# A change to a kernel

A Trainium2 kernel in Tile for eight cores. Each change is traced through the code before it is run; then its result is given, and at the end why.

## The inputs

From the reference program:

~~~python
D_MODEL = 1024
BATCH = 1
SEQ = 512
DEPTH = 1
CHUNK = 64
ROPE_THETA = 10000.0
RMS_EPS = 1e-6
NEG_INF = -1e30
A_HEADS = 8
A_HEAD_DIM = 64
A_WIDTH = A_HEADS * A_HEAD_DIM
IDX_HEADS = 8
IDX_DIM = 64
IDX_ROPE_DIM = 32
TOPK_MAX = 256
SPARSE_Q_BLOCK = 32
B_HEADS = 8
B_NOPE_DIM = 64
B_ROPE_DIM = 32
B_QK_DIM = B_NOPE_DIM + B_ROPE_DIM
B_V_DIM = 64
B_WIDTH = B_HEADS * B_V_DIM
Q_LORA = 384
KV_LORA = 256
DENSE_Q_BLOCK = 128
D_MIX = A_WIDTH + B_WIDTH
IN_SPLITS = (A_WIDTH, A_WIDTH, A_WIDTH, A_WIDTH, IDX_HEADS * IDX_DIM, IDX_DIM, IDX_HEADS,
             Q_LORA, KV_LORA, B_ROPE_DIM, B_WIDTH)
D_IN = 4 * A_WIDTH + IDX_HEADS * IDX_DIM + IDX_DIM + IDX_HEADS + Q_LORA + KV_LORA + B_ROPE_DIM + B_WIDTH
kernel_name = "hybrid_dsa_mla_parallel_heads"
_drawn_inputs = setup_float32
def setup_float32(seed: int = 0) -> dict:
    key = jax.random.key(0)
    ks = jax.random.split(key, 12)
    f32 = jnp.float32
    def gain(k, n):
        return 1.0 + 0.02 * jax.random.normal(k, (DEPTH, n), f32)
    x = jax.random.normal(ks[0], (BATCH, SEQ, D_MODEL), f32)
    norm_gain = gain(ks[1], D_MODEL)
    w_in = jax.random.normal(ks[2], (DEPTH, D_MODEL, D_IN), f32) * D_MODEL ** -0.5
    a_q_norm = gain(ks[3], A_HEAD_DIM)
    a_k_norm = gain(ks[4], A_HEAD_DIM)
    b_q_latent_norm = gain(ks[5], Q_LORA)
    b_kv_latent_norm = gain(ks[6], KV_LORA)
    w_uq = jax.random.normal(ks[7], (DEPTH, Q_LORA, B_HEADS * B_QK_DIM), f32) * Q_LORA ** -0.5
    w_ukv = jax.random.normal(ks[8], (DEPTH, KV_LORA, B_HEADS * (B_NOPE_DIM + B_V_DIM)), f32) * KV_LORA ** -0.5
    b_q_norm = gain(ks[9], B_QK_DIM)
    b_k_norm = gain(ks[10], B_QK_DIM)
    w_out = jax.random.normal(ks[11], (DEPTH, D_MIX, D_MODEL), f32) * D_MIX ** -0.5
    return {"x": x, "norm_gain": norm_gain, "w_in": w_in, "a_q_norm": a_q_norm,
            "a_k_norm": a_k_norm, "b_q_latent_norm": b_q_latent_norm,
            "b_kv_latent_norm": b_kv_latent_norm, "w_uq": w_uq, "w_ukv": w_ukv,
            "b_q_norm": b_q_norm, "b_k_norm": b_k_norm, "w_out": w_out}
def setup_float32(seed=0):
    import zlib
    import numpy as np
    out = dict(_drawn_inputs(seed))
    spreads = {}
    factors = {'norm_gain': 6.317,
     'a_q_norm': 8.0,
     'a_k_norm': 8.0,
     'b_q_latent_norm': 8.0,
     'b_kv_latent_norm': 8.0,
     'b_q_norm': 8.0,
     'b_k_norm': 8.0}
    for name, (base, spread) in spreads.items():
        noise = np.random.default_rng([zlib.crc32(name.encode()), seed]).standard_normal(out[name].shape)
        drawn = base * np.exp(spread * noise) if base else spread * noise
        out[name] = __import__('jax').numpy.asarray(drawn.astype(out[name].dtype))
    for name, factor in factors.items():
        out[name] = (out[name] * factor).astype(out[name].dtype)
    return out
def setup_inputs():
    return {k: jnp.asarray(v).astype(jnp.bfloat16) for k, v in setup_float32(0).items()}
~~~

## The kernel

This version passes the check below. Parts that the changes do not touch are left out, as marked.

~~~python
import numpy as np
from concourse import mybir
import concourse.bass as bass
BF = mybir.dt.bfloat16
F16 = mybir.dt.float16
F32 = mybir.dt.float32
ACT = mybir.ActivationFunctionType
ALU = mybir.AluOpType
AX = mybir.AxisListType
NEG = -1e30
ITERS = 3
def input_shard_spec():
    a = ("core_a", "core_b", "hbm")
    return {"w_uq": (None, None, a), "w_ukv": (None, None, a),
            "b_q_latent_norm": (None, a), "b_kv_latent_norm": (None, a)}
def _rope_tables():
    pos = np.arange(512, dtype=np.float32)
    def cs(d):
        h = d // 2
        fr = np.power(np.float32(10000.0), -np.arange(h, dtype=np.float32) * 2.0 / d).astype(np.float32)
        ang = (pos[:, None] * fr[None, :]).astype(np.float32)
        return np.cos(ang), np.sin(ang)
    def lay(a):
        return a.reshape(4, 128, -1).transpose(1, 0, 2).reshape(128, -1)
    ca, sa = cs(64)
    cb, sb = cs(32)
    return lay(np.concatenate([ca, -sa, sa], 1)), lay(np.concatenate([cb, -sb, sb], 1))
def _tables():
# ... lines 29 to 44 left out
    NT = 4 + 4 * ITERS + 4 * (ITERS - 1) + 1 + 4 + 8
# ... lines 46 to 49 left out
    sg = np.array([1, 1, -1, -1.0])
# ... lines 51 to 77 left out
def kernel(tc, ins, outs):
# ... lines 79 to 84 left out
    def const(name, arr, dt=F32):
        npdt = {F32: np.float32, BF: ml_dtypes.bfloat16, F16: np.float16}[dt]
        return nc.inline_tensor(np.ascontiguousarray(arr.astype(npdt)), name=name)
# ... lines 88 to 92 left out
    sp, ac, dve, pe, pl = nc.sync, nc.scalar, nc.vector, nc.tensor, nc.gpsimd
    ac.preload_act_table_set("natural_log_exp_and_others")
    pid = sp.partition_id()
    pidp = pl.partition_id()
    wv = w_in.rearrange("(p k) c -> p k c", k=8)
    with (
        tc.sbuf_pool(name="sb", bufs=1) as sb,
        tc.tile_pool(name="pst", bufs=2, space=bass.MemoryType.PSUM) as pst,
        tc.tile_pool(name="psm", bufs=2, space=bass.MemoryType.PSUM) as psm,
        tc.tile_pool(name="psx", bufs=1, space=bass.MemoryType.PSUM) as psx,
        tc.tile_pool(name="pss", bufs=3, space=bass.MemoryType.PSUM) as pss,
        tc.sbuf_pool(name="wk", bufs=2) as wk,
        tc.sbuf_pool(name="wk4", bufs=4) as wk4,
    ):
        T = lambda name, shape, dt=F32: sb.tile(shape, dt, name=name)
        ev_q = [T(f"ev_q{j}", [128, 8, 16], F16) for j in range(3)]
        ev_c = T("ev_c", [100, 8, 512], F16)
        ev_s = T("ev_s", [16, 512], BF)
        ev_m = [T(f"ev_m{t}", [128, 128 * (t + 1)], BF) for t in range(1, 4)]
        ev_a = T("ev_a", [128, 4, 64], F16)
        ev_b = T("ev_b", [128, 4, 64], F16)
        ev_o = T("ev_o", [128, 8, 512], BF)
        pkt = T("pkt", [128, 780], BF)
        g8 = T("g8", [128, 8], BF)
        wi = T("wi", [128, 8, 136], BF)
        xs = T("xs", [128, 4, 1024], BF)
        pft = T("pft", [128, pf.shape[1]])
        sp.dma_start(out=pkt[:], in_=d_pk[:, :])
        ac.dma_start(out=wi[:, :, 64:136], in_=wv[:, :, 2560:2632])
        sp.dma_start(out=wi[:, :, 0:64], in_=wv[:, :, bass.ds(pid * 64 + 2048, 64)])
        ac.dma_start(out=g8[:], in_=ins["norm_gain"][0].rearrange("(p k) -> p k", k=8))
        for t in range(4):
            (ac if t < 2 else sp).dma_start(out=xs[:, t, :], in_=x[128 * t:128 * (t + 1), :])
        sp.dma_start(out=pft[:], in_=d_pf[:, :])
        wl = T("wl", [128, 8, 100], BF)
        pl.memset(wl[:, :, 48:64], 0.0)
        sp.dma_start(out=wl[:, :, 0:48], in_=wv[:, :, bass.ds(pid * 48 + 2632, 48)])
        sp.dma_start(out=wl[:, :, 64:96], in_=wv[:, :, bass.ds(pid * 32 + 3016, 32)])
        sp.dma_start(out=wl[:, :, 96:100], in_=wv[:, :, bass.ds(pid * 4 + 3272, 4)])
        gl = T("gl", [100, 1], BF)
        pl.memset(gl[:], 1.0)
        sp.dma_start(out=gl[0:48], in_=ins["b_q_latent_norm"][0].rearrange("(p o) -> p o", o=1))
        sp.dma_start(out=gl[64:96], in_=ins["b_kv_latent_norm"][0].rearrange("(p o) -> p o", o=1))
        wa = T("wa", [128, 8, 320], BF)
# ... lines 137 to 139 left out
        sp.dma_start(out=gA[:, 0:64], in_=ins["a_q_norm"][0:1, :].to_broadcast([128, 64]))
        sp.dma_start(out=gA[:, 64:128], in_=ins["a_k_norm"][0:1, :].to_broadcast([128, 64]))
        gB = T("gB", [128, 192], BF)
        sp.dma_start(out=gB[:, 0:96], in_=ins["b_q_norm"][0:1, :].to_broadcast([128, 96]))
        sp.dma_start(out=gB[:, 96:192], in_=ins["b_k_norm"][0:1, :].to_broadcast([128, 96]))
        tA = T("tA", [128, 4, 96])
        sp.dma_start(out=tA[:], in_=d_tabA.rearrange("p (t c) -> p t c", t=4))
        wc = T("wc", [48, 8, 96], BF)
        sp.dma_start(out=wc[:], in_=ins["w_uq"][0].rearrange("(r p) c -> p r c", r=8))
# ... lines 149 to 151 left out
        sp.dma_start(out=wkv[64:96, :, 0:64], in_=wuv[:, :, 0:64])
        sp.dma_start(out=wkv[64:96, :, 96:160], in_=wuv[:, :, 64:128])
        sp.dma_start(out=wkv[96:100, :, 64:96], in_=d_rid[:, :, :])
        cnt_ = T("cnt_", [96, 2, 512], BF)
        sp.dma_start(out=cnt_[:], in_=d_cn[:, :, :])
# ... lines 157 to 159 left out
        for hf in range(2):
# ... lines 161 to 163 left out
        pw = psx.tile([128, 512], F32, name="i")
# ... lines 165 to 179 left out
        tDf = pft[0:96, o:o + 1]
        tgt = pft[0:96, o + 1:o + 5]
        iot = pft[0:96, o + 5:o + 13]
        E = mybir.EngineType
        with tc.collective(
            replica_groups=[list(range(8))],
            shared_outs=[*[e[:] for e in ev_q], ev_c[:], ev_s[:], *[e[:] for e in ev_m], ev_a[:], ev_b[:], ev_o[:]],
            sems=7,
        ) as cc, tc.manual_schedule(engines={E.PE, E.Activation, E.DVE, E.Pool}):
            idf = T("idf", [128, 128], F16)
            wih = T("wih", [128, 8, 136], F16)
            wil = T("wil", [128, 8, 136], F16)
            wif = T("wif", [128, 2, 136])
            g32 = T("g32", [128, 8])
            xT = T("xT", [128, 8, 512], BF)
            ssx = T("ssx", [128, 4])
            r = T("r", [128, 4])
            qk = T("qk_i", [128, 4, 2, 64])
            hl = T("hl", [128, 4, 5, 64], F16)
            m1 = T("m1", [128, 4, 2, 32])
# ... lines 200 to 203 left out
            def warm(n, w=512):
                for _ in range(n):
                    pe.matmul(pw[:, 0:w], dum[:, 0:128], dum[:, 0:w], start=True, stop=True)
            def lnexp(dst, src, scale, eps=1e-6):
                shp = list(src.shape)
                v = wk.tile(shp, F32, name="rs_" + "x".join(map(str, shp)))
                dve.tensor_scalar(out=v[:], in0=src, scalar1=scale, scalar2=eps, op0=ALU.mult, op1=ALU.add)
                ac.activation(v[:], v[:], ACT.Ln)
                ac.activation(dst, v[:], ACT.Exp, scale=-0.5)
            def xtr(t):
                xk = xs[:, t, :].rearrange("p (q k) -> p k q", k=8)
                for half in range(2):
                    ps = pst.tile([128, 4, 128], BF, name="tr")
                    for k in range(4):
                        pe.transpose(ps[:, k, :], xk[:, 4 * half + k, :], idb)
                    dst = xT[:, 4 * half:4 * half + 4, 128 * t:128 * t + 128]
                    if half and t:
                        ac.copy(dst, ps[:])
                    else:
                        dve.tensor_copy(dst, ps[:])
            def sqx(t):
                junk = wk.tile([128, 1024], BF, name="junk")
                if t < 3:
                    ac.activation(junk[:], xs[:, t, :], ACT.Square, accum_out=ssx[:, t:t + 1])
                else:
                    dve.scalar_tensor_tensor(out=junk[:], in0=xs[:, t, :], scalar=1.0, in1=xs[:, t, :],
                                             op0=ALU.mult, op1=ALU.mult, accum_out=ssx[:, t:t + 1])
            psi_box = []
            def psi_mm(t):
                if not psi_box:
                    psi_box.append(psx.tile([128, 4, 128], F32, name="i"))
                psi = psi_box[0]
                for k in range(8):
                    for n, w in enumerate((wih, wil)):
                        pe.matmul(psi[:, t, :], xT[:, k, 128 * t:128 * t + 128], w[:, k, 0:128],
                                  start=(k == 0 and n == 0), stop=(k == 7 and n == 1))
            def half_r(t):
                lnexp(r[:, t - 1:t + 1], ssx[:, t - 1:t + 1], 1.0 / 1024)
            def half_rope(t, fill=(), mid=()):
                psi = psi_box[0]
                s2 = slice(t - 1, t + 1)
                for u in (t - 1, t):
                    ac.mul(qk[:, u].rearrange("p q d -> p (q d)"), psi[:, u, :], r[:, u:u + 1])
                qv = qk[:, s2, :, 0:32].rearrange("p t q (h d) -> p t q h d", h=2)
                m1v = m1[:, s2].rearrange("p t q (h d) -> p t q h d", h=2)
                cb = tB[:, s2, 0:16].unsqueeze(2).to_broadcast([128, 2, 2, 16])
                nsb = tB[:, s2, 16:32].unsqueeze(2).to_broadcast([128, 2, 2, 16])
                psb = tB[:, s2, 32:48].unsqueeze(2).to_broadcast([128, 2, 2, 16])
                for q in range(2):
                    dve.tensor_tensor(out=m1v[:, :, q], in0=qv[:, :, q], in1=cb, op=ALU.mult)
                dve.tensor_tensor(out=m2[:, s2, :, 0:16], in0=qk[:, s2, :, 16:32], in1=nsb, op=ALU.mult)
                dve.tensor_tensor(out=m2[:, s2, :, 16:32], in0=qk[:, s2, :, 0:16], in1=psb, op=ALU.mult)
                dve.tensor_tensor(out=qk[:, s2, :, 0:32], in0=m1[:, s2], in1=m2[:, s2], op=ALU.add)
                for f in fill:
                    f()
                ac.copy(hl[:, s2, 0, :], qk[:, s2, 0, :])
                ac.copy(hl[:, s2, 2:4, :], qk[:, s2, 1:2, :].to_broadcast([128, 2, 2, 64]))
                dve.tensor_tensor(out=hl[:, s2, 1:5:3, :], in0=qk[:, s2], in1=hl[:, s2, 0:4:3, :], op=ALU.subtract)
            def half_tr(t):
                psq = pst.tile([128, 2, 128], F16, name="tr")
                us = [u for u in (t - 1, t) if u > 0]
                for u in us:
                    pe.transpose(psq[:, u % 2, :], hl[:, u, 0:2, :].rearrange("p a b -> p (a b)"), idf[:])
                for u in us:
                    dve.tensor_copy(qs[:, u - 1].rearrange("p r (c i) -> p r c i", i=8),
                                    psq[:, u % 2, :].rearrange("p (c r i) -> p r c i", r=8, i=8))
                psk = pst.tile([128, 2, 2, 128], F16, name="tr")
                for u in (t - 1, t):
                    pe.transpose(psk[:, 0, u % 2, :], hl[:, u, 2:4, :].rearrange("p a b -> p (a b)"), idf[:])
                    pe.transpose(psk[0:64, 1, u % 2, :], hl[:, u, 4, :], idf[:])
                cs2 = slice(128 * (t - 1), 128 * (t + 1))
                dve.tensor_copy(kk[:, cs2], psk[:, 0].rearrange("p a b -> p (a b)"))
                dve.tensor_copy(klo[:, cs2], psk[0:64, 1].rearrange("p a b -> p (a b)"))
            wah = T("wah", [128, 8, 320], F16)
            wlh = T("wlh", [128, 8, 100], F16)
            gl32 = T("gl32", [100, 1])
            def wah_k(k, e):
                def f():
                    if e is dve:
                        dve.tensor_scalar(out=wah[:, k, :], in0=wa[:, k, :], scalar1=g32[:, k:k + 1], scalar2=None,
                                          op0=ALU.mult)
                    else:
                        ac.mul(wah[:, k, :], wa[:, k, :], g32[:, k:k + 1])
                return f
            pl.tensor_copy(idf[:], idb)
# ... lines 289 to 292 left out
            for k in range(8):
                if k < 3:
                    dve.tensor_scalar(out=wih[:, k, :], in0=wi[:, k, :], scalar1=g32[:, k:k + 1], scalar2=None, op0=ALU.mult)
                else:
                    ac.mul(wih[:, k, :], wi[:, k, :], g32[:, k:k + 1])
            pl.tensor_tensor(out=wif[:], in0=wi[:, 6:8], in1=g8[:, 6:8].unsqueeze(2).to_broadcast([128, 2, 136]), op=ALU.mult)
            pl.tensor_tensor(out=wil[:, 6:8], in0=wif[:], in1=wih[:, 6:8], op=ALU.subtract)
            for k in range(6):
                dve.scalar_tensor_tensor(out=wil[:, k, :], in0=wi[:, k, :], scalar=g32[:, k:k + 1],
                                         in1=wih[:, k, :], op0=ALU.mult, op1=ALU.subtract)
            pl.tensor_tensor(out=wlh[:], in0=wl[:], in1=g8[:].unsqueeze(2).to_broadcast([128, 8, 100]), op=ALU.mult)
            pl.tensor_copy(gl32[:], gl[:])
            xtr(1)
# ... lines 306 to 309 left out
            xtr(3)
            psi_mm(2)
            sqx(2)
            sqx(3)
            half_r(1)
            half_r(3)
            half_rope(1)
            psc = psm.tile([100, 512], F32, name="mm")
            def psc_mm(t):
                for k in range(8):
                    pe.matmul(psc[:, 128 * t:128 * t + 128], wlh[:, k, :], xT[:, k, 128 * t:128 * t + 128],
                              start=(k == 0), stop=(k == 7))
            psc_mm(0)
# ... lines 323 to 327 left out
            pl.tensor_copy(xo[:].rearrange("p k (c i) -> p k c i", i=8),
                           xT[:].rearrange("p k (c f) -> p k c f", f=64)[:, :, 2:8, bass.ds(pidp * 8, 8)])
            for k in range(4):
                pl.tensor_tensor(out=wah[:, k, :], in0=wa[:, k, :], in1=g8[:, k:k + 1].to_broadcast([128, 320]), op=ALU.mult)
            cs_ = T("cs", [100, 512], F16)
            csq = T("csq", [100, 512], BF)
            sqs = T("sqs", [2, 512], BF)
            half_rope(3, [lambda: ac.mul(cs_[:], psc[:], gl32[:]), lambda: half_tr(1)])
            ac.activation(csq[:], psc[:], ACT.Square)
            psw = psx.tile([8, 48], F32, name="i")
            for k in range(8):
                for n, w in enumerate((wih, wil)):
                    pe.matmul(psw[:], w[:, k, 128:136], xo[:, k, :], start=(k == 0 and n == 0), stop=(k == 7 and n == 1))
            pssq = psm.tile([2, 512], F32, name="mm")
            half_tr(3)
            pe.matmul(pssq[:], ind, csq[:], start=True, stop=True)
            wT = T("wT", [8, 48])
            ac.copy(wT[:], psw[:])
            ac.copy(sqs[:], pssq[:])
            for k in (4, 5):
                wah_k(k, ac)()
            for k in (6, 7):
                wah_k(k, dve)()
            ic = cc.remote_dma_broadcast_einops(ev_c[:], cs_[:], remote_sem=cc.sems[1], repeat="R p f -> S p R f")
            iq = 0
            for j in range(3):
                iq += cc.remote_dma_broadcast_einops(ev_q[j][:], qs[:, j], remote_sem=cc.sems[0],
                                                     rearrange="R p S f -> S p R f")
            isq = cc.remote_dma_broadcast_einops(ev_s[:], sqs[:], remote_sem=cc.sems[2], repeat="R p f -> S (R p) f")
            cc.wait_inc(cc.sems[0], iq, acquire=[e[:] for e in ev_q])
            cc.wait_inc(cc.sems[1], ic, acquire=[ev_c[:]])
            cc.wait_inc(cc.sems[2], isq, acquire=[ev_s[:]])
            pl.memset(wo[0:1, :, :, 0:1], 0.0)
            for b in (0, 1):
                for q in range(4):
                    sp.dma_start(out=wo[:, b, q, :], in_=wov[b, :, q, :, :])
            gA32 = T("gA32", [128, 2, 64])
            pl.tensor_scalar_mul(gA32[:, 0], gA[:, 0:64], 0.125)
            pl.tensor_copy(gA32[:, 1], gA[:, 64:128])
            gB32 = T("gB32", [128, 192])
            pl.tensor_scalar_mul(gB32[:, 0:96], gB[:, 0:96], float(96.0 ** -0.5))
            pl.tensor_copy(gB32[:, 96:192], gB[:, 96:192])
            pa = T("pa", [128, 4, 128])
            vg = T("vg", [128, 4, 192], F16)
            sqA = T("sqA", [128, 4, 128], BF)
            ssA = T("ssA", [128, 8])
            rA = T("rA", [128, 8])
            r2 = T("r2", [128, 4])
            vps = {}
            def pa_qk(t):
                if t == 0:
                    vps["qk"] = psm.tile([128, 4, 128], F32, name="mm")
                for k in range(8):
                    pe.matmul(vps["qk"][:, t, :], xT[:, k, 128 * t:128 * t + 128], wah[:, k, 0:128],
                              start=(k == 0), stop=(k == 7))
            def pa_vg(t):
                if t % 2 == 0:
                    vps["vg", t // 2] = psm.tile([128, 2, 192], F32, name="mm")
                for k in range(8):
                    pe.matmul(vps["vg", t // 2][:, t % 2, :], xT[:, k, 128 * t:128 * t + 128], wah[:, k, 128:320],
                              start=(k == 0), stop=(k == 7))
            def vg_ev(t):
                ac.mul(vg[:, t, :], vps["vg", t // 2][:, t % 2, :], r[:, t:t + 1])
            def a_gain():
                dve.tensor_tensor(out=pa[:], in0=vps["qk"][:],
                                  in1=gA32[:].rearrange("p q d -> p (q d)").unsqueeze(1).to_broadcast([128, 4, 128]),
                                  op=ALU.mult)
            def a_sq():
                ac.activation(sqA[:], vps["qk"][:], ACT.Square)
            def a_red():
                dve.tensor_reduce(out=ssA[:], in_=sqA[:].rearrange("p t (q d) -> p (t q) d", q=2), axis=AX.X, op=ALU.add)
                dve.tensor_tensor(out=ssA[:].rearrange("p (t q) -> p t q", q=2), in0=ssA[:].rearrange("p (t q) -> p t q", q=2),
                                  in1=r2[:].unsqueeze(2).to_broadcast([128, 4, 2]), op=ALU.mult)
                lnexp(rA[:], ssA[:], 1.0 / 64)
            def a_r():
                dve.tensor_tensor(out=rA[:].rearrange("p (t q) -> p t q", q=2), in0=rA[:].rearrange("p (t q) -> p t q", q=2),
                                  in1=r[:].unsqueeze(2).to_broadcast([128, 4, 2]), op=ALU.mult)
            psh = psx.tile([128, 48], F32, name="i")
            pe.matmul(psh[:], cH, wT[:], start=True, stop=True)
            wsel = T("wsel", [128, 3, 96])
            for d in range(2):
                dve.tensor_tensor(out=wsel[:, :, 48 * d:48 * d + 48], in0=psh[:].unsqueeze(1).to_broadcast([128, 3, 48]),
                                  in1=cE[:, :, 48 * d:48 * d + 48], op=ALU.mult)
            dve.tensor_tensor(out=r2[:], in0=r[:], in1=r[:], op=ALU.mult)
            rel = [T(f"rel{j}", [128, 512]) for j in range(3)]
            for j in (2, 1, 0):
                L = 128 * (j + 2)
                S = pss.tile([128, 512], F32, name="S")
                lq = ev_q[j][:].rearrange("p h q -> p (h q)")
                pe.matmul(S[:, 0:L], lq, kk[:, 0:L], start=True, stop=False)
                pe.matmul(S[:, 0:L], lq[0:64], klo[:, 0:L], start=False, stop=True)
                if j == 1:
                    dve.tensor_scalar_max(rel[j][:, 0:L], S[:, 0:L], 0.0)
                else:
                    ac.activation(rel[j][:, 0:L], S[:, 0:L], ACT.Relu)
            psc2 = psx.tile([96, 512], F32, name="i")
            for j in (2, 1, 0):
                L = 128 * (j + 2)
                pe.matmul(psc2[:, 0:L], wsel[:, j, :], rel[j][:, 0:L], start=(j == 2), stop=(j == 0))
            for t in range(4):
                pa_qk(t)
            junk2 = T("junk2", [96, 512], F16)
            SS = T("SS", [96, 1])
            rs = T("rs", [96, 1])
            s16 = T("s16", [96, 512], F16)
            sn = T("sn", [48, 512])
            jv = T("jv", [96, 2, 512], F16)
            ja = T("ja", [96, 2, 512], F16)
            ac.activation(junk2[:], psc2[:], ACT.Square, accum_out=SS[:])
            lnexp(rs[:], SS[:], 1.0 / 512, 1e-30)
            dve.scalar_tensor_tensor(out=s16[:], in0=psc2[:], scalar=rs[:], in1=cnt_[:, 0, :], op0=ALU.mult, op1=ALU.add)
            def sn_fin():
                ac.mul(sn[:], psc2[0:48, :], rs[0:48])
                pl.tensor_tensor(out=sn[:], in0=sn[:], in1=cnt_[0:48, 1, :], op=ALU.add)
            tt_box = [tt1]
            def search_a(k):
                tt = tt_box[0]
                cv = T(f"cv{k}", [96, 4])
                for u in range(2):
                    ac.activation(ja[:, u], s16[:], ACT.Sign, bias=tt[:, 2 + u:3 + u], accum_out=cv[:, 2 + u:3 + u])
                    dve.tensor_scalar(out=jv[:, u], in0=s16[:], scalar1=tt[:, u:u + 1], scalar2=None,
                                      op0=ALU.is_ge, op1=ALU.add, accum_out=cv[:, u:u + 1])
                pre = T(f"pre{k}", [96, 4])
                if k == ITERS - 1:
                    dve.tensor_tensor(out=pre[:, 0:1], in0=tt[:, 0:1], in1=tDf, op=ALU.add)
                else:
                    dve.tensor_tensor(out=pre[:], in0=tt, in1=tD[k], op=ALU.add)
                return cv, pre
            def search_b(k, cv, pre):
                nn = T(f"nn{k}", [96, 1], BF)
                jn = T(f"jn{k}", [96, 4])
                dve.scalar_tensor_tensor(out=jn[:], in0=cv[:], scalar=1.0, in1=tgt, op0=ALU.mult, op1=ALU.is_ge,
                                         accum_out=nn[:])
                pn = psx.tile([96, 1], F32, name="i")
                pe.matmul(pn[:], cP, nn[:], start=True, stop=True)
                nt = T(f"nt{k}", [96, 4])
                w = 1 if k == ITERS - 1 else 4
                dve.scalar_tensor_tensor(out=nt[:, 0:w], in0=stS[k][:, 0:w], scalar=pn[:], in1=pre[:, 0:w],
                                         op0=ALU.mult, op1=ALU.add)
                tt_box[0] = nt[:]
# ... lines 468 to 477 left out
            def a_mul():
                for q in range(2):
                    for h in range(2):
                        pl.tensor_tensor(out=a1[:, :, q, h], in0=pav[:, :, q, h], in1=tA[:, :, 0:32], op=ALU.mult)
                        pl.tensor_tensor(out=a2[:, :, q, h], in0=pav[:, :, q, 1 - h],
                                         in1=tA[:, :, 32 + 32 * h:64 + 32 * h], op=ALU.mult)
            def a_add():
                pl.tensor_tensor(out=a1[:], in0=a1[:], in1=a2[:], op=ALU.add)
            def a_scale():
                dve.tensor_tensor(out=qkh[:], in0=a1[:].rearrange("p t q h d -> p (t q) (h d)"),
                                  in1=rA[:].unsqueeze(2).to_broadcast([128, 8, 64]), op=ALU.mult)
            def a_tr(q):
                dst = (qTA, kTA)[q]
                ps = pst.tile([64, 512], F16, name="tr")
                for t in range(4):
                    pe.transpose(ps[:, 128 * t:128 * t + 128], qkh[:, 2 * t + q, :], idf[:])
                ac.copy(dst[:], ps[:])
# ... lines 495 to 508 left out
            def b_r():
                psr = pst.tile([128, 4, 2], F32, name="tr")
                for t in range(4):
                    pe.matmul(psr[:, t, :], ev_s[:, 128 * t:128 * t + 128], ind2, start=True, stop=True)
                dve.tensor_tensor(out=ml[:], in0=psr[:], in1=r2[:].unsqueeze(2).to_broadcast([128, 4, 2]), op=ALU.mult)
                lnexp(rl[:].rearrange("p a b -> p (a b)"), ml[:].rearrange("p a b -> p (a b)"), 1.0)
            def b_r2():
                dve.tensor_tensor(out=rl[:], in0=rl[:], in1=r[:].unsqueeze(2).to_broadcast([128, 4, 2]), op=ALU.mult)
                dve.tensor_tensor(out=rl2[:], in0=rl[:], in1=rl[:], op=ALU.mult)
            def b_mm():
                bps["q"] = pss.tile([128, 4, 96], F32, name="S")
                bps["k"] = pss.tile([128, 4, 96], F32, name="S")
                bps["v"] = pss.tile([128, 4, 64], F32, name="S")
                for t in range(4):
                    for R in range(8):
                        lk = ev_c[64:100, R, 128 * t:128 * t + 128]
                        pe.matmul(bps["k"][:, t, :], lk, wkv[64:100, R, 0:96], start=(R == 0), stop=(R == 7))
                        pe.matmul(bps["q"][:, t, :], ev_c[0:48, R, 128 * t:128 * t + 128], wc[:, R, :],
                                  start=(R == 0), stop=(R == 7))
                for t in range(4):
                    for R in range(8):
                        lk = ev_c[64:100, R, 128 * t:128 * t + 128]
                        pe.matmul(bps["v"][:, t, :], lk, wkv[64:100, R, 96:160], start=(R == 0), stop=(R == 7))
            def b_gain(q):
                g = gB32[:, 96 * q:96 * q + 96].unsqueeze(1).to_broadcast([128, 4, 96])
                dve.tensor_tensor(out=pb[:, :, q, :], in0=bps["qk"[q]][:], in1=g, op=ALU.mult)
            def b_sq(q):
                ac.activation(sqB[:, :, q, :], bps["qk"[q]][:], ACT.Square)
            def b_v():
                dve.tensor_tensor(out=vb[:], in0=bps["v"][:], in1=rl[:, :, 1:2].to_broadcast([128, 4, 64]), op=ALU.mult)
            def b_red():
                dve.tensor_reduce(out=ssB[:, :, 0:1], in_=sqB[:, :, 0, :].unsqueeze(2), axis=AX.X, op=ALU.add)
                dve.tensor_reduce(out=ssB[:, :, 1:2], in_=sqB[:, :, 1, 0:64].unsqueeze(2), axis=AX.X, op=ALU.add)
                dve.tensor_reduce(out=ssB[:, :, 2:3], in_=sqB[:, :, 1, 64:96].unsqueeze(2), axis=AX.X, op=ALU.add)
            def b_norm():
                dve.tensor_tensor(out=ssB[:, :, 0:2], in0=ssB[:, :, 0:2], in1=rl2[:], op=ALU.mult)
                dve.tensor_tensor(out=ssB[:, :, 2], in0=ssB[:, :, 2], in1=r2[:], op=ALU.mult)
                dve.tensor_tensor(out=ssB[:, :, 1], in0=ssB[:, :, 1], in1=ssB[:, :, 2], op=ALU.add)
                lnexp(fB[:, :, 0:2], ssB[:, :, 0:2], 1.0 / 96)
            def b_norm2():
                dve.tensor_tensor(out=fB[:, :, 2], in0=fB[:, :, 1], in1=r[:], op=ALU.mult)
                dve.tensor_tensor(out=fB[:, :, 0:2], in0=fB[:, :, 0:2], in1=rl[:], op=ALU.mult)
            pbr = pb[:, :, :, 64:96].rearrange("p t q (h d) -> p t q h d", h=2)
            def b_mul(q):
                for h in range(2):
                    pl.tensor_tensor(out=b1[:, :, q, h], in0=pbr[:, :, q, h], in1=tB[:, :, 0:16], op=ALU.mult)
                    pl.tensor_tensor(out=b2[:, :, q, h], in0=pbr[:, :, q, 1 - h],
                                     in1=tB[:, :, 16 + 16 * h:32 + 16 * h], op=ALU.mult)
            def b_add():
                pl.tensor_tensor(out=b1[:], in0=b1[:], in1=b2[:], op=ALU.add)
            def b_scale():
                dve.tensor_tensor(out=qkb[:, :, 0, 0:64], in0=pb[:, :, 0, 0:64],
                                  in1=fB[:, :, 0:1].to_broadcast([128, 4, 64]), op=ALU.mult)
                dve.tensor_tensor(out=qkb[:, :, 1, 0:64], in0=pb[:, :, 1, 0:64],
                                  in1=fB[:, :, 1:2].to_broadcast([128, 4, 64]), op=ALU.mult)
                dve.tensor_tensor(out=qkb[:, :, :, 64:96], in0=b1[:].rearrange("p t q h d -> p t q (h d)"),
                                  in1=fB[:, :, 0:3:2].unsqueeze(3).to_broadcast([128, 4, 2, 32]), op=ALU.mult)
            def b_tr(q):
                dst = (qTB, kTB)[q]
                ps = pst.tile([96, 512], F16, name="tr")
                for t in range(4):
                    pe.transpose(ps[:, 128 * t:128 * t + 128], qkb[:, t, q, :], idf[:])
                ac.copy(dst[:], ps[:])
            class Att:
                def __init__(self, t, qT, kT, v, mask, gate, mix, pool, name):
                    self.__dict__.update(t=t, qT=qT, kT=kT, v=v, mask=mask, gate=gate, mix=mix, pool=pool, name=name)
                def scores(self):
                    t, L = self.t, 128 * (self.t + 1)
                    self.S = self.pool.tile([128, 512], F32, name=self.name)
                    pe.matmul(self.S[:, 0:L], self.qT[:, 128 * t:128 * t + 128], self.kT[:, 0:L], start=True, stop=False)
                    if self.mask is None:
                        pe.matmul(self.S[:, L - 128:L], dmk[:, 0:128], dmk[:, 128:256], start=False, stop=True)
                def addmask(self):
                    pe.matmul(self.S[:, 0:128 * (self.t + 1)], idb, self.mask[:], start=False, stop=True)
                def soft(self):
                    L = 128 * (self.t + 1)
                    nm = wk4.tile([128, 1], F32, name="nm")
                    dve.tensor_reduce(out=nm[:], in_=self.S[:, 0:L], axis=AX.X, op=ALU.max, negate=True)
                    self.P = wk4.tile([128, 512], F16, name="P")
                    Z = wk4.tile([128, 1], F32, name="Z")
                    ac.activation(self.P[:, 0:L], self.S[:, 0:L], ACT.Exp, bias=nm[:], accum_out=Z[:])
                    self.Z = Z
                def pv(self):
                    t = self.t
                    pt = pst.tile([128, 4, 128], F16, name="tr")
                    for kb in range(t + 1):
                        pe.transpose(pt[:, kb, :], self.P[:, 128 * kb:128 * kb + 128], idf[:])
                    rz = wk4.tile([128, 1], F32, name="rz")
                    dve.reciprocal(rz[:], self.Z[:])
                    PT = wk.tile([128, 4, 128], F16, name="PT")
                    dve.tensor_copy(PT[:, 0:t + 1, :], pt[:, 0:t + 1, :])
                    po = psx.tile([128, 64], F32, name="i")
                    for kb in range(t + 1):
                        pe.matmul(po[:], PT[:, kb, :], self.v[:, kb, :], start=(kb == 0), stop=(kb == t))
                    dve.scalar_tensor_tensor(out=self.mix[:, t, :], in0=po[:], scalar=rz[:], in1=self.gate,
                                             op0=ALU.mult, op1=ALU.mult)
            def send_mix(mix, ev, sem):
                ps = pst.tile([64, 512], F16, name="tr")
                for t in range(4):
                    pe.transpose(ps[:, 128 * t:128 * t + 128], mix[:, t, :], idf[:])
                ms = wk.tile([64, 8, 64], F16, name="ms")
                dve.tensor_copy(ms[:].rearrange("p r t -> p (r t)"), ps[:])
                n = cc.remote_dma_broadcast_einops(ev[:], ms[:], remote_sem=sem,
                                                   rearrange="R (q f) S t -> S (R f) q t", sizes={"q": 4, "f": 16})
                cc.wait_inc(sem, n, acquire=[ev[:]])
            mixa = T("mixa", [128, 4, 64], F16)
            mixb = T("mixb", [128, 4, 64], F16)
            va = vg[:, :, 0:64]
            AB = [Att(t, qTB, kTB, vb, None, sg[:, t, 64:128], mixb, pss, "S") for t in range(4)]
            AA = [Att(t, qTA, kTA, va, None if t == 0 else ev_m[t - 1], sg[:, t, 0:64], mixa,
                      psm if t >= 2 else pss, "mm" if t >= 2 else "S") for t in range(4)]
            cv, pre = search_a(0)
            b_mm()
            b_r()
            sn_fin()
            a_gain()
            a_mul()
            search_b(0, cv, pre)
            pa_vg(0)
            pa_vg(1)
            cv, pre = search_a(1)
            a_sq()
            a_add()
            b_r2()
            b_gain(1)
            search_b(1, cv, pre)
            pa_vg(2)
            pa_vg(3)
            cv, pre = search_a(2)
            b_sq(1)
            a_red()
            a_r()
            search_b(2, cv, pre)
            b_mul(1)
            hi = tt_box[0][0:48, 0:1]
            Sf = T("Sf", [48, 1])
            z = T("z", [48, 512])
            m8 = T("m8", [48, 8])
            j8 = T("j8", [48, 8])
            thr = T("thr", [48, 1])
# ... lines 649 to 657 left out
            for t in range(1, 4):
                L = 128 * (t + 1)
                tot += cc.remote_dma_broadcast_einops(
                    ev_m[t - 1][:], mk[16 * (t - 1):16 * t, 0:L], remote_sem=cc.sems[4],
                    repeat="R (a i) f -> S (a R i) f", sizes={"a": 2, "i": 8})
            cc.wait_inc(cc.sems[4], tot, acquire=[e[:] for e in ev_m])
            a_scale()
            a_tr(1)
            a_tr(0)
            b_gain(0)
            for t in range(4):
                vg_ev(t)
            dve.tensor_scalar_max(gc[:], gv, -40.0)
            ac.activation(ge[:], gc[:], ACT.Exp, scale=-1.0)
            ac.activation(ge[:], ge[:], ACT.Ln, bias=1.0)
            ac.activation(ge[:], ge[:], ACT.Exp, scale=-1.0)
            pl.tensor_tensor(out=sg[:], in0=gv, in1=ge[:], op=ALU.mult)
            b_mul(0)
            b_add()
            for t in (3, 2):
                AA[t].scores()
                AA[t].addmask()
            AA[3].soft()
            b_sq(0)
            AA[2].soft()
            AA[1].scores()
            AA[1].addmask()
            AA[0].scores()
            AA[3].pv()
            AA[1].soft()
            b_v()
            AA[2].pv()
            b_red()
            b_norm()
            b_norm2()
            AA[0].soft()
            b_scale()
            AA[1].pv()
            b_tr(1)
            AA[0].pv()
            b_tr(0)
            send_mix(mixa, ev_a, cc.sems[5])
            AB[3].scores()
            AB[2].scores()
            AB[3].soft()
            AB[2].soft()
            AB[3].pv()
            AB[1].scores()
            AB[0].scores()
            AB[1].soft()
            AB[2].pv()
            AB[0].soft()
            AB[1].pv()
            AB[0].pv()
            send_mix(mixb, ev_b, cc.sems[3])
            po = psm.tile([128, 512], F32, name="mm")
            for b, ev in ((0, ev_a), (1, ev_b)):
                for q in range(4):
                    for hf in range(2):
                        pe.matmul(po[64 * hf:64 * hf + 64, :], ev[:, q, :], wo[:, b, q, 512 * hf:512 * hf + 512],
                                  start=(b == 0 and q == 0), stop=(b == 1 and q == 3))
            oo = T("oo", [128, 512], BF)
            dve.tensor_tensor(out=oo[:], in0=po[:], in1=xr[:], op=ALU.add)
            n = cc.remote_dma_broadcast_einops(ev_o[:], oo[:], remote_sem=cc.sems[6], repeat="R p f -> S p R f")
            cc.wait_inc(cc.sems[6], n, acquire=[ev_o[:]])
        ov = out.rearrange("(r p) (h d) -> h p r d", r=8, h=2)
        for hf in range(2):
            [sp, ac][hf].dma_start(out=ov[hf], in_=ev_o[64 * hf:64 * hf + 64])
~~~

## The check

Each version is built for the chip and then run in the instruction-level simulator with its race detector on. The run must end, and the outputs must be finite and agree with the reference within bounds. A version can fail by a data race, a semaphore race, a deadlock, NaN or inf, wrong values, a read of memory that it has not written, or a refusal by the build. The simulator fills memory that was never written with NaN and refuses most reads of bytes that still belong to an earlier tile. Tile gives a tile its slot at its first write; tiles of one tag take their slots in the order in which the code first writes them, while other ready work may be reordered; a deadlock over slots is found when the kernel is built.

## Change 1, to the kernel above

~~~diff
--- before.py
+++ after.py
@@ -111,7 +111,7 @@
         ev_m = [T(f"ev_m{t}", [128, 128 * (t + 1)], BF) for t in range(1, 4)]
         ev_a = T("ev_a", [128, 4, 64], F16)
         ev_b = T("ev_b", [128, 4, 64], F16)
-        ev_o = T("ev_o", [128, 8, 512], BF)
+        ev_o = [T(f"ev_o{h}", [64, 8, 512], BF) for h in range(2)]
         pkt = T("pkt", [128, 780], BF)
         g8 = T("g8", [128, 8], BF)
         wi = T("wi", [128, 8, 136], BF)
@@ -183,8 +183,8 @@
         E = mybir.EngineType
         with tc.collective(
             replica_groups=[list(range(8))],
-            shared_outs=[*[e[:] for e in ev_q], ev_c[:], ev_s[:], *[e[:] for e in ev_m], ev_a[:], ev_b[:], ev_o[:]],
-            sems=7,
+            shared_outs=[*[e[:] for e in ev_q], ev_c[:], ev_s[:], *[e[:] for e in ev_m], ev_a[:], ev_b[:], *[e[:] for e in ev_o]],
+            sems=8,
         ) as cc, tc.manual_schedule(engines={E.PE, E.Activation, E.DVE, E.Pool}):
             idf = T("idf", [128, 128], F16)
             wih = T("wih", [128, 8, 136], F16)
@@ -274,7 +274,44 @@
                 cs2 = slice(128 * (t - 1), 128 * (t + 1))
                 dve.tensor_copy(kk[:, cs2], psk[:, 0].rearrange("p a b -> p (a b)"))
                 dve.tensor_copy(klo[:, cs2], psk[0:64, 1].rearrange("p a b -> p (a b)"))
+            gA32 = T("gA32", [128, 2, 64])
+            gB32 = T("gB32", [128, 192])
             wah = T("wah", [128, 8, 320], F16)
+            pa = T("pa", [128, 4, 128])
+            vg = T("vg", [128, 4, 192], F16)
+            sqA = T("sqA", [128, 4, 128], BF)
+            ssA = T("ssA", [128, 8])
+            rA = T("rA", [128, 8])
+            r2 = T("r2", [128, 4])
+            vps = {}
+            def pa_qk(t):
+                if t == 0:
+                    vps["qk"] = pss.tile([128, 4, 128], F32, name="S")
+                for k in range(8):
+                    pe.matmul(vps["qk"][:, t, :], xT[:, k, 128 * t:128 * t + 128], wah[:, k, 0:128],
+                              start=(k == 0), stop=(k == 7))
+            def pa_vg(t):
+                if t % 2 == 0:
+                    vps["vg", t // 2] = psm.tile([128, 2, 192], F32, name="mm")
+                for k in range(8):
+                    pe.matmul(vps["vg", t // 2][:, t % 2, :], xT[:, k, 128 * t:128 * t + 128], wah[:, k, 128:320],
+                              start=(k == 0), stop=(k == 7))
+            def vg_ev(t):
+                ac.mul(vg[:, t, :], vps["vg", t // 2][:, t % 2, :], r[:, t:t + 1])
+            def a_gain():
+                dve.tensor_tensor(out=pa[:], in0=vps["qk"][:],
+                                  in1=gA32[:].rearrange("p q d -> p (q d)").unsqueeze(1).to_broadcast([128, 4, 128]),
+                                  op=ALU.mult)
+            def a_sq():
+                ac.activation(sqA[:], vps["qk"][:], ACT.Square)
+            def a_red():
+                dve.tensor_reduce(out=ssA[:], in_=sqA[:].rearrange("p t (q d) -> p (t q) d", q=2), axis=AX.X, op=ALU.add)
+                dve.tensor_tensor(out=ssA[:].rearrange("p (t q) -> p t q", q=2), in0=ssA[:].rearrange("p (t q) -> p t q", q=2),
+                                  in1=r2[:].unsqueeze(2).to_broadcast([128, 4, 2]), op=ALU.mult)
+                lnexp(rA[:], ssA[:], 1.0 / 64)
+            def a_r():
+                dve.tensor_tensor(out=rA[:].rearrange("p (t q) -> p t q", q=2), in0=rA[:].rearrange("p (t q) -> p t q", q=2),
+                                  in1=r[:].unsqueeze(2).to_broadcast([128, 4, 2]), op=ALU.mult)
             wlh = T("wlh", [128, 8, 100], F16)
             gl32 = T("gl32", [100, 1])
             def wah_k(k, e):
@@ -313,7 +350,7 @@
             sqx(3)
             half_r(1)
             half_r(3)
-            half_rope(1)
+            half_rope(1, [lambda: wah_k(5, ac)(), wah_k(4, dve), wah_k(6, dve), wah_k(7, dve)])
             psc = psm.tile([100, 512], F32, name="mm")
             def psc_mm(t):
                 for k in range(8):
@@ -339,15 +376,13 @@
                 for n, w in enumerate((wih, wil)):
                     pe.matmul(psw[:], w[:, k, 128:136], xo[:, k, :], start=(k == 0 and n == 0), stop=(k == 7 and n == 1))
             pssq = psm.tile([2, 512], F32, name="mm")
+            pa_qk(0)
             half_tr(3)
             pe.matmul(pssq[:], ind, csq[:], start=True, stop=True)
             wT = T("wT", [8, 48])
             ac.copy(wT[:], psw[:])
+            pa_qk(1)
             ac.copy(sqs[:], pssq[:])
-            for k in (4, 5):
-                wah_k(k, ac)()
-            for k in (6, 7):
-                wah_k(k, dve)()
             ic = cc.remote_dma_broadcast_einops(ev_c[:], cs_[:], remote_sem=cc.sems[1], repeat="R p f -> S p R f")
             iq = 0
             for j in range(3):
@@ -361,47 +396,10 @@
             for b in (0, 1):
                 for q in range(4):
                     sp.dma_start(out=wo[:, b, q, :], in_=wov[b, :, q, :, :])
-            gA32 = T("gA32", [128, 2, 64])
             pl.tensor_scalar_mul(gA32[:, 0], gA[:, 0:64], 0.125)
             pl.tensor_copy(gA32[:, 1], gA[:, 64:128])
-            gB32 = T("gB32", [128, 192])
             pl.tensor_scalar_mul(gB32[:, 0:96], gB[:, 0:96], float(96.0 ** -0.5))
             pl.tensor_copy(gB32[:, 96:192], gB[:, 96:192])
-            pa = T("pa", [128, 4, 128])
-            vg = T("vg", [128, 4, 192], F16)
-            sqA = T("sqA", [128, 4, 128], BF)
-            ssA = T("ssA", [128, 8])
-            rA = T("rA", [128, 8])
-            r2 = T("r2", [128, 4])
-            vps = {}
-            def pa_qk(t):
-                if t == 0:
-                    vps["qk"] = psm.tile([128, 4, 128], F32, name="mm")
-                for k in range(8):
-                    pe.matmul(vps["qk"][:, t, :], xT[:, k, 128 * t:128 * t + 128], wah[:, k, 0:128],
-                              start=(k == 0), stop=(k == 7))
-            def pa_vg(t):
-                if t % 2 == 0:
-                    vps["vg", t // 2] = psm.tile([128, 2, 192], F32, name="mm")
-                for k in range(8):
-                    pe.matmul(vps["vg", t // 2][:, t % 2, :], xT[:, k, 128 * t:128 * t + 128], wah[:, k, 128:320],
-                              start=(k == 0), stop=(k == 7))
-            def vg_ev(t):
-                ac.mul(vg[:, t, :], vps["vg", t // 2][:, t % 2, :], r[:, t:t + 1])
-            def a_gain():
-                dve.tensor_tensor(out=pa[:], in0=vps["qk"][:],
-                                  in1=gA32[:].rearrange("p q d -> p (q d)").unsqueeze(1).to_broadcast([128, 4, 128]),
-                                  op=ALU.mult)
-            def a_sq():
-                ac.activation(sqA[:], vps["qk"][:], ACT.Square)
-            def a_red():
-                dve.tensor_reduce(out=ssA[:], in_=sqA[:].rearrange("p t (q d) -> p (t q) d", q=2), axis=AX.X, op=ALU.add)
-                dve.tensor_tensor(out=ssA[:].rearrange("p (t q) -> p t q", q=2), in0=ssA[:].rearrange("p (t q) -> p t q", q=2),
-                                  in1=r2[:].unsqueeze(2).to_broadcast([128, 4, 2]), op=ALU.mult)
-                lnexp(rA[:], ssA[:], 1.0 / 64)
-            def a_r():
-                dve.tensor_tensor(out=rA[:].rearrange("p (t q) -> p t q", q=2), in0=rA[:].rearrange("p (t q) -> p t q", q=2),
-                                  in1=r[:].unsqueeze(2).to_broadcast([128, 4, 2]), op=ALU.mult)
             psh = psx.tile([128, 48], F32, name="i")
             pe.matmul(psh[:], cH, wT[:], start=True, stop=True)
             wsel = T("wsel", [128, 3, 96])
@@ -424,8 +422,6 @@
             for j in (2, 1, 0):
                 L = 128 * (j + 2)
                 pe.matmul(psc2[:, 0:L], wsel[:, j, :], rel[j][:, 0:L], start=(j == 2), stop=(j == 0))
-            for t in range(4):
-                pa_qk(t)
             junk2 = T("junk2", [96, 512], F16)
             SS = T("SS", [96, 1])
             rs = T("rs", [96, 1])
@@ -570,6 +566,7 @@
                     pe.transpose(ps[:, 128 * t:128 * t + 128], qkb[:, t, q, :], idf[:])
                 ac.copy(dst[:], ps[:])
             class Att:
+                acopy = False
                 def __init__(self, t, qT, kT, v, mask, gate, mix, pool, name):
                     self.__dict__.update(t=t, qT=qT, kT=kT, v=v, mask=mask, gate=gate, mix=mix, pool=pool, name=name)
                 def scores(self):
@@ -596,7 +593,7 @@
                     rz = wk4.tile([128, 1], F32, name="rz")
                     dve.reciprocal(rz[:], self.Z[:])
                     PT = wk.tile([128, 4, 128], F16, name="PT")
-                    dve.tensor_copy(PT[:, 0:t + 1, :], pt[:, 0:t + 1, :])
+                    (ac.copy if self.acopy else dve.tensor_copy)(PT[:, 0:t + 1, :], pt[:, 0:t + 1, :])
                     po = psx.tile([128, 64], F32, name="i")
                     for kb in range(t + 1):
                         pe.matmul(po[:], PT[:, kb, :], self.v[:, kb, :], start=(kb == 0), stop=(kb == t))
@@ -614,32 +611,35 @@
             mixa = T("mixa", [128, 4, 64], F16)
             mixb = T("mixb", [128, 4, 64], F16)
             va = vg[:, :, 0:64]
-            AB = [Att(t, qTB, kTB, vb, None, sg[:, t, 64:128], mixb, pss, "S") for t in range(4)]
+            AB = [Att(t, qTB, kTB, vb, None, sg[:, t, 64:128], mixb, (pss, psm)[t % 2], ("S", "mm")[t % 2]) for t in range(4)]
             AA = [Att(t, qTA, kTA, va, None if t == 0 else ev_m[t - 1], sg[:, t, 0:64], mixa,
-                      psm if t >= 2 else pss, "mm" if t >= 2 else "S") for t in range(4)]
-            cv, pre = search_a(0)
+                      pss, "S") for t in range(4)]
             b_mm()
             b_r()
+            pa_qk(2)
+            pa_qk(3)
+            cv, pre = search_a(0)
             sn_fin()
+            b_gain(1)
+            b_mul(1)
+            search_b(0, cv, pre)
+            pa_vg(0)
+            cv, pre = search_a(1)
+            b_sq(1)
+            b_r2()
+            b_gain(0)
+            b_mul(0)
+            b_add()
+            search_b(1, cv, pre)
+            pa_vg(1)
+            cv, pre = search_a(2)
+            b_sq(0)
             a_gain()
             a_mul()
-            search_b(0, cv, pre)
-            pa_vg(0)
-            pa_vg(1)
-            cv, pre = search_a(1)
-            a_sq()
             a_add()
-            b_r2()
-            b_gain(1)
-            search_b(1, cv, pre)
+            search_b(2, cv, pre)
             pa_vg(2)
             pa_vg(3)
-            cv, pre = search_a(2)
-            b_sq(1)
-            a_red()
-            a_r()
-            search_b(2, cv, pre)
-            b_mul(1)
             hi = tt_box[0][0:48, 0:1]
             Sf = T("Sf", [48, 1])
             z = T("z", [48, 512])
@@ -661,52 +661,52 @@
                     ev_m[t - 1][:], mk[16 * (t - 1):16 * t, 0:L], remote_sem=cc.sems[4],
                     repeat="R (a i) f -> S (a R i) f", sizes={"a": 2, "i": 8})
             cc.wait_inc(cc.sems[4], tot, acquire=[e[:] for e in ev_m])
+            a_sq()
+            b_red()
+            b_norm()
+            b_v()
+            a_red()
+            b_norm2()
+            b_scale()
+            b_tr(1)
+            b_tr(0)
+            a_r()
             a_scale()
             a_tr(1)
             a_tr(0)
-            b_gain(0)
             for t in range(4):
                 vg_ev(t)
             dve.tensor_scalar_max(gc[:], gv, -40.0)
+            AB[3].scores()
+            AB[2].scores()
+            AB[3].soft()
+            AA[3].scores()
+            AA[3].addmask()
+            AA[2].scores()
+            AA[2].addmask()
             ac.activation(ge[:], gc[:], ACT.Exp, scale=-1.0)
             ac.activation(ge[:], ge[:], ACT.Ln, bias=1.0)
             ac.activation(ge[:], ge[:], ACT.Exp, scale=-1.0)
             pl.tensor_tensor(out=sg[:], in0=gv, in1=ge[:], op=ALU.mult)
-            b_mul(0)
-            b_add()
-            for t in (3, 2):
-                AA[t].scores()
-                AA[t].addmask()
             AA[3].soft()
-            b_sq(0)
+            AB[2].soft()
+            AB[3].pv()
             AA[2].soft()
+            AA[3].pv()
             AA[1].scores()
             AA[1].addmask()
-            AA[0].scores()
-            AA[3].pv()
+            AB[1].scores()
             AA[1].soft()
-            b_v()
             AA[2].pv()
-            b_red()
-            b_norm()
-            b_norm2()
-            AA[0].soft()
-            b_scale()
-            AA[1].pv()
-            b_tr(1)
-            AA[0].pv()
-            b_tr(0)
-            send_mix(mixa, ev_a, cc.sems[5])
-            AB[3].scores()
-            AB[2].scores()
-            AB[3].soft()
-            AB[2].soft()
-            AB[3].pv()
-            AB[1].scores()
-            AB[0].scores()
             AB[1].soft()
             AB[2].pv()
+            AA[0].scores()
+            AB[0].scores()
+            AA[0].soft()
+            AA[1].pv()
             AB[0].soft()
+            AA[0].pv()
+            send_mix(mixa, ev_a, cc.sems[5])
             AB[1].pv()
             AB[0].pv()
             send_mix(mixb, ev_b, cc.sems[3])
@@ -718,8 +718,10 @@
                                   start=(b == 0 and q == 0), stop=(b == 1 and q == 3))
             oo = T("oo", [128, 512], BF)
             dve.tensor_tensor(out=oo[:], in0=po[:], in1=xr[:], op=ALU.add)
-            n = cc.remote_dma_broadcast_einops(ev_o[:], oo[:], remote_sem=cc.sems[6], repeat="R p f -> S p R f")
-            cc.wait_inc(cc.sems[6], n, acquire=[ev_o[:]])
+            for hf in range(2):
+                ps_ = slice(64 * hf, 64 * hf + 64)
+                n = cc.remote_dma_broadcast_einops(ev_o[hf][:], oo[ps_, :], remote_sem=cc.sems[6 + hf], repeat="R p f -> S p R f")
+                cc.wait_inc(cc.sems[6 + hf], n, acquire=[ev_o[hf][:]])
         ov = out.rearrange("(r p) (h d) -> h p r d", r=8, h=2)
         for hf in range(2):
-            [sp, ac][hf].dma_start(out=ov[hf], in_=ev_o[64 * hf:64 * hf + 64])
+            [sp, ac][hf].dma_start(out=ov[hf], in_=ev_o[hf][:])
~~~

### Trace

1. The hunks, in order.
 - `ev_o` becomes two [64, 8, 512] tiles.
 - `shared_outs` lists both; `sems` goes from 7 to 8.
 - `gA32`, `gB32`, `pa`, `vg` and the `pa_*`/`a_*` helpers move up. `vps["qk"]` changes from pool `psm`, tag "mm", to pool `pss`, tag "S".
 - `half_rope(1)` takes four `wah_k` fills for k = 5, 4, 6, 7.
 - `pa_qk(0)` and `pa_qk(1)` move before the sends; the old `wah_k` loops go.
 - The old definitions and the four-trip `pa_qk` loop are removed.
 - `acopy = False` is added, with a choice of copy in `pv`.
 - `AB` uses `pss`/`psm` by parity of t; `AA` uses `pss` only.
 - The search section is reordered: `b_mm`, `b_r`, `pa_qk(2)`, `pa_qk(3)`, then the searches with the B and A work spread differently.
 - The attention section is reordered.
 - The final broadcast is split over semaphores 6 and 7, and the output DMAs read one tile each.

2. `ev_o`. Each half sends `oo[ps_, :]`, 64 partitions by 512, with `repeat="R p f -> S p R f"` into [64, 8, 512]. hf = 0 uses `cc.sems[6]` and hf = 1 uses `cc.sems[7]`; eight semaphores make index 7 valid. Each wait acquires its own tile, and `ov[hf]` has 64 rows matching `ev_o[hf]`. No semaphore is shared between the two halves. `oo` is written whole by the one `dve.tensor_tensor` before either send. The total bytes per partition grow by 8 KiB, since a 64-partition tile still reserves its bytes on all partitions; the full sum cannot be formed because tile allocations are among the omitted lines.

3. `wah`. `wah_k(5, ac)()` runs inside a lambda; the others are functions that `for f in fill: f()` calls. So k = 4..7 are written during `half_rope(1)`, from `wa` and `g32`, both available by then (`g32` is already read by the `wih` loop). k = 0..3 are written by Pool before `half_rope(3)`. `pa_qk(0)` comes after both in the text, so all eight k planes have a writer. `ac.mul` and `dve.tensor_scalar` on SBUF operands are legal.

4. `gA32`, `gB32`, `r2`. The tiles are created earlier, but the Pool writes stay before `a_gain` and `b_gain`. `r2` is still written by `dve.tensor_tensor(out=r2[:], ...)` before `b_r` and `a_red`. No read precedes its write.

5. Tag "S". `pss` has `bufs=3` and the diff does not alter it. Who holds a slot, and until when?
 - `pa_qk(0)` first writes `vps["qk"]`: slot 0. Its readers are `a_gain` (in the third search) and `a_sq` (after the mask sends). It also awaits writes from `pa_qk(2)` and `pa_qk(3)`. Slot 0 stays taken until `a_sq`.
 - The loop `for j in (2, 1, 0)`: j = 2 takes slot 1, j = 1 takes slot 2, j = 0 waits for the `ac.activation` Relu of j = 2 to release slot 1. That Relu needs only finished matmuls. This closes.
 - `b_mm` then first writes `bps["k"]`, `bps["q"]`, `bps["v"]` in that order. k takes slot 2 after the j = 1 max, q takes slot 1 after the j = 0 Relu. v needs a third slot, and slot 0 belongs to `vps["qk"]`.

6. Can any slot be freed before v's first matmul? That matmul stands in the PE stream before `b_r`, `pa_qk(2)`, `pa_qk(3)` and the `pn` matmul of `search_b(0)`. The block is under `tc.manual_schedule(engines={E.PE, E.Activation, E.DVE, E.Pool})`, which names PE as written-order.
 - Slot 0 (qk): `a_sq` reads all four t, and t = 2, 3 come from `pa_qk(2)` and `pa_qk(3)`, behind v on PE. Not freed.
 - k's slot: readers are `b_gain(1)` on DVE and `b_sq(1)` on ACT. `b_gain(1)` follows `search_a(0)`. `b_sq(1)` follows the `Sign` activations of `search_a(1)`, whose `bias=tt[...]` is `nt` from `search_b(0)`. That needs `pe.matmul(pn[:], cP, nn[:])`, which is behind v on PE. Not freed.
 - q's slot: `b_gain(0)` and `b_sq(0)` come in the second and third searches, behind the same `pn`. Not freed.
 The cycle is: v's matmul → `b_sq(1)` → `search_a(1)` → `search_b(0)` → `pn` on PE → v's matmul. Before the change qk sat in "mm", so v could take the slot that j = 2 left.

7. `bps["qk"[q]]` picks q for q = 0 and k for q = 1, so both tiles are read by `b_gain` and `b_sq`. Nothing printed frees a fourth bank: `pst` 2, `psm` 2, `psx` 1 and `pss` 3 already make the eight banks that the Trainium skill's PSUM page gives per partition.

8. Later "S" and "mm" users. "S": AB2, AA3, AA2, AA1, AA0, AB0. AA1 waits for AA3's `soft`, written before `AA[1].scores()`; AA0 and AB0 likewise follow the `soft` of older tiles. "mm": vg0, vg1, AB3, AB1, `po`; `vg_ev` precedes `AB[3].scores()`. These close.

9. `wk4` tag "P", four slots, order AB3, AA3, AB2, AA2, AA1, AB1, AA0, AB0. AA1 needs `AB[3].pv()`, AB1 needs `AA[3].pv()`, AA0 needs `AA[2].pv()`, AB0 needs `AB[2].pv()`; each is written earlier. `acopy` is False everywhere, so DVE still copies `PT`.

10. B order. `b_mul(1)`, `b_mul(0)`, then `b_add`; `b_sq(1)` and `b_sq(0)` precede `b_red`; `b_r2` precedes `b_norm` and `b_v`. The values would have their producers.

11. Weighing. Steps 2 to 4 and 8 to 10 show no fault. Steps 5 and 6 show three held "S" slots with a fourth demanded by PE ahead of the work that would release any of them. This holds whatever the timing, given PE and ACT kept in written order. The only doubt is whether the scheduler may move ready PE work past v. The forecast is a slot deadlock, found when the kernel is built.

Verdict before the run: it deadlocks (chance of passing: 9 in 100).

### Result

The version deadlocked.

~~~text
concourse.bass_interp.DeadlockException: Deadlock detected!
Tile S_587 (needed by I-652, InstMatmult from kernel.py::527) is waiting for a slot of tag 'S' (without tag= or offset=, a tile's tag is its name) of pool 'pss' (bufs=3); all of that tag's slots are held by S_470, S_585, S_586.
If the tiles on a line above must be live at the same time, raise bufs= for their tag or give some of them another tag.
Core 0, ins I-653, InstMatmult from kernel.py::527 deadlocked waiting for instruction I-652, InstMatmult from kernel.py::527 to start in instruction I-653
Core 0, ins I-654, InstMatmult from kernel.py::527 deadlocked waiting for instruction I-653, InstMatmult from kernel.py::527 to start in instruction I-654
Core 0, ins I-661, InstMatmult from kernel.py::527 deadlocked waiting for instruction I-659, InstMatmult from kernels/tile_own_e
~~~

## Trying a fix

Steps 5 and 6 hold: S_587 is `bps["v"]`, needed by I-652; S_470 is `vps["qk"]`, S_585 and S_586 are q and k; the message ends cut. V needs a slot elsewhere: `psm`, whose early release by `b_v` keeps `pa_vg(2)` from repeating the fault.

~~~diff
--- before.py
+++ after.py
@@ -515,5 +515,5 @@
                 bps["q"] = pss.tile([128, 4, 96], F32, name="S")
                 bps["k"] = pss.tile([128, 4, 96], F32, name="S")
-                bps["v"] = pss.tile([128, 4, 64], F32, name="S")
+                bps["v"] = psm.tile([128, 4, 64], F32, name="mm")
                 for t in range(4):
                     for R in range(8):
@@ -628,4 +628,5 @@
             b_sq(1)
             b_r2()
+            b_v()
             b_gain(0)
             b_mul(0)
@@ -665,5 +666,4 @@
             b_red()
             b_norm()
-            b_v()
             a_red()
             b_norm2()
~~~

With v in "mm", qk, k and q fill the three "S" slots and PE passes `b_mm`. V follows `psc` and `pssq`; vg0 takes the other slot, and vg1 gets v's once `b_v`, now right after `b_r2`, has read it. No bank is added. The risks are the extra 8 KiB of `ev_o` and a fault in the reordered attention that the deadlock hid; the printed slot orders close. Chance of passing: 85 in 100.

The patched version passed the check.

The run confirms that no slot deadlock is left and that the result is right; the patched version was not run on a chip. The patch cures the fault and keeps the change but for the place of `b_v`. The slot of vg1 now waits for `b_v`, but that adds no order: DVE, kept in written order, runs `b_v` before the `nn` of `search_b(1)`, and PE needs that `nn` for a `pn` matmul that stands before `pa_vg(2)`. No run tested the move of `b_v` alone. The try's claim that early release "keeps `pa_vg(2)` from repeating the fault" is not shown: it could rest only on left-out lines 649 to 657.

## Why change 1 failed

A slot of a tag comes free only when every use of its tile is done. An engine kept in written order must therefore not first write a tile whose slot is freed only by work that waits for that engine's later instructions. The rule comes from `bufs=3` and `tc.manual_schedule`. Before the change qk sat under "mm", and the three "S" tiles of the `rel` loop were released by reads that need no PE work behind v's first matmul.

On a chip. The build stops while the instructions are being ordered, so no program exists and nothing reaches a chip.

The trace in hindsight. Steps 5 and 6 decided it. The last sentence of step 6 names the wrong slot: before the change the three tiles of the `rel` loop had a slot each, and v, third of the B tiles to be written, would follow j = 0, not j = 2. The verdict does not turn on it. Step 6 rested on PE keeping written order, which the result supports; the doubt about moving ready work past v is settled. Step 2's space sum was left open; the patched version keeps both `ev_o` tiles and passes, so they fit.

To carry over. When a change moves a tile to another tag, or makes it live longer, under a manual schedule, count that tag's live tiles at each first write against `bufs`. Where the count exceeds `bufs`, check that the release which the write waits for does not depend on work behind the waiting instruction on its own engine.
